# A change to a kernel

A Trainium2 kernel in Tile. Each change is traced through the code before it is run; then its result is given, and at the end why.

## The inputs

From the reference program:

~~~python
D_MODEL = 1024
BATCH = 1
SEQ = 1024
DEPTH = 1
DEC_BATCH = 8
DEC_SEQ = 8
PAST_LEN = 8192
PAGE_SIZE = 128
BRANCH_W = D_MODEL // 2
N_BRANCH = 3
N_POOL_GROUPS = 4
POOL_WINDOWS = (2, 4, 8, 16)
POOL_GROUP_W = BRANCH_W // N_POOL_GROUPS
POOL_BUF = max(POOL_WINDOWS) - 1
CONV_WIDTH = 31
CONV_BUF = CONV_WIDTH - 1
N_MEM = 256
N_XHEADS = 4
XHEAD_DIM = BRANCH_W // N_XHEADS
N_IN_SLICES = 7
IN_COLS = N_IN_SLICES * BRANCH_W + N_BRANCH * D_MODEL
EPS = 1e-6
kernel_name = "hybrid_pool_conv_memattn_decoder_step"
_drawn_inputs = setup_inputs
def setup_inputs(seed: int = 0) -> dict:
    key = jax.random.key(seed)
    ks = jax.random.split(key, 24)
    f = jnp.float32
    W = BRANCH_W
    nrm = lambda k, shape, s: jax.random.normal(k, shape, f) * s
    return {
        "x_prompt": nrm(ks[0], (BATCH, SEQ, D_MODEL), 1.0),
        "x_sample": nrm(ks[1], (DEC_BATCH, DEC_SEQ, D_MODEL), 1.0),
        "state_pool": nrm(ks[2], (DEPTH, DEC_BATCH, POOL_BUF, W), 1.0),
        "state_conv": nrm(ks[3], (DEPTH, DEC_BATCH, CONV_BUF, W), 0.5),
        "cache_mem_k": nrm(ks[4], (DEPTH, DEC_BATCH, N_MEM, N_XHEADS, XHEAD_DIM), 1.0),
        "cache_mem_v": nrm(ks[5], (DEPTH, DEC_BATCH, N_MEM, N_XHEADS, XHEAD_DIM), 1.0),
        "mem_prompt": nrm(ks[6], (BATCH, N_MEM, D_MODEL), 1.0),
        "norm_pre": 1.0 + nrm(ks[7], (DEPTH, D_MODEL), 0.05),
        "norm_post": 1.0 + nrm(ks[8], (DEPTH, D_MODEL), 0.05),
        "mem_norm": 1.0 + nrm(ks[9], (DEPTH, D_MODEL), 0.05),
        "w_mem_kv": nrm(ks[10], (DEPTH, D_MODEL, 2 * W), D_MODEL ** -0.5),
        "w_in": nrm(ks[11], (DEPTH, D_MODEL, IN_COLS), D_MODEL ** -0.5),
        "pool_w": nrm(ks[12], (DEPTH, N_POOL_GROUPS, POOL_GROUP_W, POOL_GROUP_W), POOL_GROUP_W ** -0.5),
        "pool_scale": 1.0 + nrm(ks[13], (DEPTH, W), 0.1),
        "conv_w": nrm(ks[14], (DEPTH, CONV_WIDTH, W), CONV_WIDTH ** -0.5),
        "conv_b": nrm(ks[15], (DEPTH, W), 0.02),
        "conv_ln_g": 1.0 + nrm(ks[16], (DEPTH, W), 0.05),
        "conv_ln_b": nrm(ks[17], (DEPTH, W), 0.02),
        "w_branch": nrm(ks[18], (DEPTH, N_BRANCH, W, D_MODEL), W ** -0.5),
        "w_out": nrm(ks[19], (DEPTH, D_MODEL, D_MODEL), D_MODEL ** -0.5),
    }
def setup_inputs(seed=0):
    import zlib
    import numpy as np
    out = dict(_drawn_inputs(seed))
    spreads = {}
    factors = {'conv_b': 3.39, 'conv_ln_b': 7.128}
    for name, (base, spread) in spreads.items():
        noise = np.random.default_rng([zlib.crc32(name.encode()), seed]).standard_normal(out[name].shape)
        drawn = base * np.exp(spread * noise) if base else spread * noise
        out[name] = __import__('jax').numpy.asarray(drawn.astype(out[name].dtype))
    for name, factor in factors.items():
        out[name] = (out[name] * factor).astype(out[name].dtype)
    return out
~~~

## The kernel

This version passes the check below. Parts that the changes do not touch are left out, as marked.

~~~python
import concourse.bass as bass
import concourse.tile as tile
from concourse import mybir
from concourse.masks import make_identity
from concourse._compat import with_exitstack
F32 = mybir.dt.float32
F16 = mybir.dt.float16
AF = mybir.ActivationFunctionType
ALU = mybir.AluOpType
AX = mybir.AxisListType
P = 128
D = 1024
KT = D // P
S = 1024
DB = 8
DS = 8
NS = DB * DS
T = S + NS
W = 512
WT = W // P
NMEM = 256
H = 4
HD = 128
WINS = (2, 4, 8, 16)
PB = 15
CW = 31
CB = CW - 1
EPS = 1e-6
TOK = [(0, 364), (364, 364), (728, 360)]
HALF = S // 2
NQ = 24
LN_AT = 39
LDPR = (9, 3)
NWS = 7
RATES = [(1.1, 2.2), (1, 1.4), (0.9, 1), (1, 1.2), (2.3, 1.4), (1.1, 1.8), (0.8, 0.9), (1.3, 0.2), (0.8, 1)]
CONV_PINNED = 1
WAIT = "wait"
WS = 16.0
GATE0 = 7 * W
@with_exitstack
def hybrid_layer_kernel(ctx, tc, i, o):
    nc = tc.nc
    cst = ctx.enter_context(tc.tile_pool(name="cst", bufs=1))
    sb = ctx.enter_context(tc.tile_pool(name="sb", bufs=1))
    psp = ctx.enter_context(tc.tile_pool(name="psp", bufs=4, space=bass.MemoryType.PSUM))
    cnt = [0]
    def nm(p):
        cnt[0] += 1
        return f"{p}{cnt[0]}"
    def pm():
        return psp.tile([P, 512], F32, tag="pm", bufs=4, name=nm("pm"))
    def pb():
        return psp.tile([P, 512], F32, tag="pb", bufs=4, name=nm("pb"))
    def Q(shape, dt=F32):
        return sb.tile(shape, dt, tag="Q", bufs=NQ, name=nm("q"))
    def half(shape=(P, HALF), dt=F32):
        return sb.tile(list(shape), dt, tag="half", bufs=5, name=nm("h"))
    def tiny(shape, dt=F32):
        return sb.tile(shape, dt, tag="tiny", bufs=24, name=nm("t"))
    def hilo(src, hi, lo, scale=1.0, eng=None):
        nc.scalar.activation(hi, src, AF.Copy, scale=scale)
        if isinstance(scale, float) and scale == 1.0:
            (eng or nc.vector).tensor_tensor(lo, src, hi, ALU.subtract)
        else:
            nc.vector.scalar_tensor_tensor(lo, src, scale, hi, ALU.mult, ALU.subtract)
    def mm3(out, wx, start=True, stop=True, partial=False, pinned=False):
        n = len(wx)
        for j, (wh, wl, xh, xl) in enumerate(wx):
            ins = nc.tensor.matmul(out, wh, xh, start=start and j == 0, stop=False, skip_group_check=partial)
            if pinned and j == 0:
                tc.keep_in_program_order(ins)
            nc.tensor.matmul(out, wh, xl, start=False, stop=False, skip_group_check=partial)
            nc.tensor.matmul(out, wl, xh, start=False, stop=stop and j == n - 1, skip_group_check=partial)
    jobs, rest = [], []
    conv_q = []
    def job_step():
        for queue in (jobs, rest):
            for _ in range(len(queue)):
                if not queue:
                    break
                g = queue.pop(0)
                try:
                    said = next(g)
                except StopIteration:
                    continue
                queue.insert(1, g)
                if said is not WAIT:
                    return
    def drain_jobs():
        while jobs or rest:
            job_step()
    ready = {}
    def until(what, bi):
        def f():
            while ready.get((what, bi), 0) < WT:
                job_step()
        return f
    def now(what, bi, n=1):
        ready[what, bi] = ready.get((what, bi), 0) + n
    def conv_step(n):
        for _ in range(min(n, len(conv_q))):
            conv_q.pop(0)()
    ident = cst.tile([P, P], F32, name="ident")
    make_identity(nc, ident)
    ones = cst.tile([P, P], F32, name="ones")
    nc.gpsimd.memset(ones, 1.0)
    meanw = cst.tile([P, P], F32, name="meanw")
    nc.gpsimd.memset(meanw, 1.0 / W)
    eps = cst.tile([P, 1], F32, name="eps")
    nc.gpsimd.memset(eps, EPS)
    nc.scalar.activation(tiny([P, 1]), eps, AF.Sqrt)
    def newton(s, v, shape, sc=1.0):
        p, n = shape
# ... lines 114 to 116 left out
        if n == 1:
            nc.vector.scalar_tensor_tensor(t, r, v, r, ALU.mult, ALU.mult)
        else:
            nc.vector.tensor_tensor(t, r, r, ALU.mult)
            nc.vector.tensor_tensor(t, t, v, ALU.mult)
        nc.vector.tensor_scalar(t, t, -0.5, 1.5, ALU.mult, ALU.add)
        nc.vector.scalar_tensor_tensor(r, r, sc, t, ALU.mult, ALU.mult)
        return r
    def rstd_of(ss, inv_n, sc=1.0):
        p, n = ss.shape
        s = tiny([P, n])[:p]
        nc.scalar.activation(s, ss, AF.Sqrt, scale=inv_n, bias=eps[:p])
        v = tiny([P, n])[:p]
        nc.vector.tensor_scalar(v, ss, inv_n, EPS, ALU.mult, ALU.add)
        return newton(s, v, (p, n), sc)
    def load(src, rows, eng=None):
        x = Q([P, D])
        (eng or nc.sync).dma_start(out=x[:rows], in_=src)
        return x[:rows]
    def rstds(xs):
        ss = tiny([P, len(xs)])[: xs[0].shape[0]]
        for t, x in enumerate(xs):
            nc.scalar.activation(junk[: x.shape[0]], x, AF.Square, accum_out=ss[:, t : t + 1])
        return rstd_of(ss, 1.0 / D)
    BO = cst.tile([P, 7, 2, 4, HALF], F16, name="BO")
    junk = BO[:, 6].rearrange("p a k n -> p (a k n)")[:, : 2 * D].bitcast(F32)
    xt = [load(i["x_prompt"][0, t * P : (t + 1) * P, :], P) for t in range(2)]
    gpr = half((8, P))
    nc.sync.dma_start(out=gpr, in_=i["norm_pre"].rearrange("a (r c) -> (a r) c", c=P))
    xt += [load(i["x_prompt"][0, t * P : (t + 1) * P, :], P) for t in range(2, 4)]
    raw0 = {}
    def new_ws():
        return sb.tile([P, 2, 4, P], F16, tag="ws", bufs=NWS, name=nm("ws"))
    def new_raw():
        return sb.tile([P, 4, 2 * P], F32, tag="raw", bufs=4, name=nm("raw"))
    def load_pair(kh, c0):
        raw = new_raw()
        src = i["w_in"][0, kh * HALF : (kh + 1) * HALF, c0 : c0 + 2 * P]
        nc.sync.dma_start(out=raw, in_=src.rearrange("(k p) c -> p k c", p=P))
        return raw
    FIRST = 3 * W
    xt += [load(i["x_prompt"][0, t * P : (t + 1) * P, :], P) for t in range(4, 8)]
    raw0 = [load_pair(kh, FIRST) for kh in range(2)]
    xt += [load(i["x_prompt"][0, t * P : (t + 1) * P, :], P) for t in range(8, 8)]
    xs = load(i["x_sample"].rearrange("b s d -> (b s) d"), NS)
    mems = [load(i["mem_prompt"][0, t * P : (t + 1) * P, :], P) for t in range(2)]
    par = half((P, P))
    rows = [("mem_norm", 8), ("pool_scale", 4), ("conv_b", 4), ("conv_ln_g", 4), ("conv_ln_b", 4)]
    r0 = 0
    for name, n in rows:
        nc.sync.dma_start(out=par[r0 : r0 + n, :], in_=i[name].rearrange("a (r c) -> (a r) c", c=P))
        r0 += n
    cwr = half((CW * WT, P))
    nc.sync.dma_start(out=cwr, in_=i["conv_w"].rearrange("a j (r c) -> (a j r) c", c=P))
    B11, B21, B22, T1, T2, T3, T4 = range(7)
    BS = cst.tile([P, 2, KT, NS], F16, name="BS")
    g_pre = cst.tile([P, KT], F32, name="g_pre")
    def scale_x(xs, r, act):
        for t, x in enumerate(xs):
            if act:
                nc.scalar.activation(x, x, AF.Copy, scale=r[:, t : t + 1])
            else:
                nc.vector.tensor_scalar(x, x, r[:, t : t + 1], None, ALU.mult)
    def flip(k, t, bank=pb):
        p = bank()
        for c, x in enumerate(xt[4 * t : 4 * t + 4]):
            nc.tensor.transpose(p[:, c * P : (c + 1) * P], x[:, k * P : (k + 1) * P], ident)
        return p, g_pre[:, k : k + 1]
    def bo(n, k):
        return BO[:, n, 0, k, :], BO[:, n, 1, k, :]
    sg0, mem = {}, {}
    def startup():
        p = pb()
        nc.tensor.transpose(p[:, :KT], gpr, ident[:KT, :KT])
        nc.vector.tensor_copy(g_pre, p[:, :KT])
        w0 = [new_ws() for _ in range(4)]
        hx = [Q([P, 2, HALF]) for _ in range(4)]
        def first_w(j):
            hilo(raw0[j // 2][:, :, (j % 2) * P : (j % 2 + 1) * P], w0[j][:, 0], w0[j][:, 1], WS)
        r = rstds(xt[0:4])
        ps = [flip(k, 0, pb if k < 4 else pm) for k in range(KT - 1)]
        dg = half()
        for t in range(4):
            nc.vector.tensor_scalar(dg[:, t * P : (t + 1) * P], ident, r[:, t : t + 1], None, ALU.mult)
        p = pm()
        for t in range(4):
            nc.tensor.matmul(p[:, t * P : (t + 1) * P], ones, dg[:, t * P : (t + 1) * P], start=True, stop=True)
        rb = half()
        nc.scalar.activation(rb, p, AF.Copy)
        ps.append(flip(KT - 1, 0))
        first_w(0)
        rs_ = []
        for k in range(KT):
            p, gk = ps[k]
            f = hx[k % 4][:, k // 4, :]
            nc.vector.scalar_tensor_tensor(f, p, gk, rb, ALU.mult, ALU.mult)
            hilo(f, *bo(B11 if k < 4 else B21, k % 4), eng=nc.gpsimd if k % 2 else None)
            if k == 2:
                first_w(2)
            if k in (3, 7):
                rs_.append(rstds(xt[k + 1 - k // 4 * 2 : k + 3 - k // 4 * 2]))
        xs_r = rstds([xs])
        mem["r"] = rstds(mems)
        sg0.update({r: Q([P, T]) for r in range(2)})
        def first(r, t0, ops):
            p = pm()
            for kh in range(2):
                w, n = w0[2 * kh + r], ops[kh]
                mm3(p, [(w[:, 0, k, :], w[:, 1, k, :], n(k)[0], n(k)[1]) for k in range(4)], kh == 0, kh == 1)
            nc.scalar.activation(sg0[r][:, t0 : t0 + HALF], p, AF.Sigmoid, scale=1.0 / WS)
        first(0, 0, [lambda k: bo(B11, k), lambda k: bo(B21, k)])
        scale_x(xt[4:6], rs_[0], True)
        scale_x(xt[6:8], rs_[1], False)
        first_w(1)
        first_w(3)
        b12 = [Q([P, 2, 2, HALF], F16) for _ in range(2)]
        tq = [Q([P, 2, HALF]) for _ in range(4)]
        def second_half(k):
            p, gk = flip(k, 1)
            nc.vector.scalar_tensor_tensor(tq[k][:, 0], p, gk, hx[k][:, 0], ALU.mult, ALU.subtract)
            hilo(p, b12[k // 2][:, 0, k % 2], b12[k // 2][:, 1, k % 2], gk)
            p, gk = flip(k + 4, 1)
            nc.vector.scalar_tensor_tensor(tq[k][:, 1], p, gk, tq[k][:, 0], ALU.mult, ALU.subtract)
            hilo(p, *bo(B22, k), gk)
            hilo(tq[k][:, 0], *bo(T1, k), eng=nc.gpsimd)
        second_half(0)
        yield
        first(1, 0, [lambda k: bo(B11, k), lambda k: bo(B21, k)])
        yield
        for k in range(1, 4):
            second_half(k)
            yield
        for k in range(4):
            hilo(tq[k][:, 1], *bo(T2, k))
        for r in range(2):
            first(r, HALF, [lambda k: (b12[k // 2][:, 0, k % 2], b12[k // 2][:, 1, k % 2]), lambda k: bo(B22, k)])
            for k in (2 * r, 2 * r + 1):
                t3, t4 = half(), half()
                nc.gpsimd.tensor_tensor(t3, tq[k][:, 1], hx[k][:, 0], ALU.subtract)
                nc.gpsimd.tensor_tensor(t4, hx[k][:, 1], tq[k][:, 1], ALU.subtract)
                hilo(t3, *bo(T3, k))
                hilo(t4, *bo(T4, k), eng=nc.gpsimd)
            if r:
                break
            nc.vector.tensor_scalar(xs, xs, xs_r, None, ALU.mult)
            p = pb()
            for k in range(KT):
                nc.tensor.transpose(p[:, k * NS : (k + 1) * NS], xs[:, k * P : (k + 1) * P], ident[:NS, :NS])
            hs_ = half()
            nc.vector.tensor_tensor(
                hs_.rearrange("p (k n) -> p k n", k=KT), p.rearrange("p (k n) -> p k n", k=KT),
                g_pre.unsqueeze(2).to_broadcast([P, KT, NS]), ALU.mult)
            hilo(hs_, BS[:, 0].rearrange("p k n -> p (k n)"), BS[:, 1].rearrange("p k n -> p (k n)"))
        p = pm()
        for r in range(2):
            for kh in range(2):
# ... lines 273 to 275 left out
    def mem_kv():
        memT = [Q([P, 2, KT // 2, NMEM], F16) for _ in range(2)]
        for t, m in enumerate(mems):
            nc.vector.tensor_scalar(m, m, mem["r"][:, t : t + 1], None, ALU.mult)
        def wload(hf, kp):
            raw = Q([P, 2, W])
            src = i["w_mem_kv"][0, kp * 2 * P : (kp + 1) * 2 * P, hf * W : (hf + 1) * W]
            nc.sync.dma_start(out=raw, in_=src.rearrange("(k p) c -> p k c", p=P))
            return raw
        yield
        for k in range(0, KT, 2):
            p = pb()
            for kk in range(2):
                for t, m in enumerate(mems):
# ... lines 290 to 297 left out
        for hf in range(2):
            pkv = [pb(), pb()]
            nxt = wload(hf, 0)
            for kp in range(4):
# ... lines 302 to 307 left out
                for kk in range(2):
                    k = 2 * kp + kk
                    for m in range(2):
                        sl = slice(m * P, (m + 1) * P)
                        mh, ml = (memT[k // 4][:, part, k % 4, sl] for part in range(2))
                        mm3(pkv[m], [(mh, ml, w[:, 0, kk], w[:, 1, kk])], start=k == 0, stop=k == KT - 1)
            kv = Q([P, 2, W])
            for m in range(2):
                nc.scalar.activation(kv[:, m, :], pkv[m], AF.Copy, scale=1.0 / WS)
            nc.sync.dma_start(out=o["mem_v" if hf else "mem_k"][0, 0].rearrange("(m p) h d -> p m (h d)", p=P), in_=kv)
            yield
            if hf:
# ... lines 320 to 322 left out
            for h in range(0, H, 2):
                p = pb()
                for a in range(2):
                    for m in range(2):
# ... lines 327 to 333 left out
    us = cst.tile([P, WT, DB, CB + DS], F32, name="us")
    es = cst.tile([P, WT, DB, PB + DS], F32, name="es")
    corr = cst.tile([P, WT, 16], F32, name="corr")
    pws = cst.tile([P, 2, WT, P], F16, name="pws")
    def states():
# ... lines 339 to 342 left out
        nc.sync.dma_start(out=stp, in_=i["state_pool"][0].rearrange("b r c -> (b r) c"))
        pwr = Q([P, WT, P])
        nc.sync.dma_start(out=pwr, in_=i["pool_w"][0].rearrange("g c d -> c g d"))
        yield
        for ch in range(WT):
            p = pb()
            for a in range(2):
                nc.tensor.transpose(p[:, a * 120 : (a + 1) * 120], stc[:, a, ch * P : (ch + 1) * P], ident[:120, :120])
            nc.scalar.activation(us[:, ch, :, :CB], p[:, :240].rearrange("p (b j) -> p b j", b=DB), AF.Copy)
            if ch % 2:
                yield
        p = pb()
        for g in range(WT):
            nc.tensor.transpose(p[:, g * 120 : (g + 1) * 120], stp[:, g * P : (g + 1) * P], ident[:120, :120])
        nc.scalar.activation(es[:, :, :, :PB], p[:, :480].rearrange("p (g b j) -> p g b j", g=WT, b=DB), AF.Copy)
        nc.gpsimd.memset(corr, 1.0)
        for g, win in enumerate(WINS):
# ... lines 360 to 368 left out
    def mm_op(out, w, n, start, stop, pinned=False):
        mm3(out, [(w[:, 0, k, :], w[:, 1, k, :], BO[:, n, 0, k, :], BO[:, n, 1, k, :]) for k in range(4)], start, stop, True, pinned)
    def mm_smp(out, w, kh, start, stop):
        mm3(out, [(w[:, 0, k, :], w[:, 1, k, :], BS[:, 0, 4 * kh + k, :], BS[:, 1, 4 * kh + k, :]) for k in range(4)], start, stop)
    early = {}
    def pair(c0, dest, block, smp, sc=1.0 / WS, src=None, late=False):
        v = {}
        def ldw(kh):
            def f():
                v["raw", kh] = load_pair(kh, c0)
            return f
        def A(r, kh):
            return src(r, kh) if src else v["raw", kh][:, :, r * P : (r + 1) * P]
        def sop(name, a, b, op):
            out = sb.tile([P, 4, P], F32, tag="sr", bufs=3, name=nm("sr"))
            v[name] = [out[:, k] for k in range(4)] if src else out
            for x, y, z in zip(v[name], a, b) if src else [(out, a, b)]:
                nc.gpsimd.tensor_tensor(x, y, z, op)
        def spl(name, what):
            w = v["w", name] = new_ws()
            if src:
                for k, x in enumerate(what()):
                    hilo(x, w[:, 0, k], w[:, 1, k], 1.0)
            else:
                hilo(what(), w[:, 0], w[:, 1], WS)
        def post(dst, ps, base):
            nc.vector.scalar_tensor_tensor(dst, ps, sc, base, ALU.mult, ALU.add)
        def prep_a11():
            spl("a11", lambda: A(0, 0))
        def prep0():
            if not ahead:
                prep_a11()
            sop("s1", A(1, 0), A(1, 1), ALU.add)
            sop("s2", v["s1"], A(0, 0), ALU.subtract)
        def prep1():
            spl("s1", lambda: v["s1"])
            sop("s4", A(0, 1), v["s2"], ALU.subtract)
        def prep2():
            spl("s2", lambda: v["s2"])
            sop("s3", A(0, 0), A(1, 0), ALU.subtract)
        def prep3():
            spl("a12", lambda: A(0, 1))
        def prep4():
            spl("s3", lambda: v["s3"])
        def prep5():
            spl("a22", lambda: A(1, 1))
            if smp:
                spl("a21", lambda: A(1, 0))
        def prep6():
            spl("s4", lambda: v["s4"])
        def kept(name, ps):
            v[name] = half()
            nc.scalar.activation(v[name], ps, AF.Copy, scale=sc)
        def m0():
            v["b"] = pm()
            mm_op(v["b"], v["w", "a11"], B11, True, False)
        def e0():
            kept("p1", v["b"])
        def m1():
            v["d"] = pm()
            mm_op(v["d"], v["w", "s1"], T1, True, False)
        def m2():
            mm_op(v["b"], v["w", "s2"], T2, False, False)
        def e2():
            kept("u2", v["b"])
        def m3():
            v["a"] = pm()
            mm_op(v["a"], v["w", "a12"], B21, True, True, bool(src) and not late)
        def e3():
            c = dest(0, 0)
            post(c, v["a"], v["p1"])
            block(0, 0, c, None)
        def m4():
            mm_op(v["b"], v["w", "s3"], T3, False, False)
        def e4():
            kept("u3", v["b"])
            c = dest(1, HALF)
            post(c, v["d"], v["u3"])
            block(1, HALF, c, None)
        def m5():
            if smp:
                v["s"] = pm()
                mm_smp(v["s"][:, :NS], v["w", "a11"], 0, True, False)
                mm_smp(v["s"][:, :NS], v["w", "a12"], 1, False, True)
                mm_smp(v["s"][:, NS : 2 * NS], v["w", "a22"], 1, True, False)
                mm_smp(v["s"][:, NS : 2 * NS], v["w", "a21"], 0, False, True)
            mm_op(v["b"], v["w", "a22"], T4, False, True)
        def e5():
            for r in range(2) if smp else ():
                smp(r, v["s"][:, r * NS : (r + 1) * NS])
            block(1, 0, v["b"], sc)
        def m6():
            mm_op(v["d"], v["w", "s4"], B22, False, True)
        def e6():
            c = dest(0, HALF)
            post(c, v["d"], v["u2"])
            block(0, HALF, c, None)
        ahead = not stages
        preps = [prep0, prep1, prep2, prep3, prep4, prep5, prep6]
        mms = [m0, m1, m2, m3, m4, m5, m6]
        evs = [e0, None, e2, e3, e4, e5, e6]
        loads = [] if src else [ldw(0), ldw(1)]
        if late:
            preps = [None, *preps[:5], lambda: (prep5(), prep6())]
        if ahead:
            early.update(
                load=[*loads], first=lambda: (prep_a11(), m0(), e0()),
                second=lambda: (prep3(), m3()))
            loads, preps[3], mms[0], evs[0], mms[3] = [], None, None, None, None
        for j in range(7):
            stages.append([loads if j == 0 else [], preps[j], mms[j], evs[j], [], *rate])
    def after(f):
        stages[-1][4].append(f)
    U, Y = [None] * WT, [None] * WT
    def logistic(dst, src, scale, near_exp):
        if near_exp:
            nc.scalar.activation(dst, src, AF.Tanh, scale=0.5 * scale)
            nc.vector.tensor_scalar(dst, dst, 0.5, 0.5, ALU.mult, ALU.add)
        else:
            nc.scalar.activation(dst, src, AF.Sigmoid, scale=scale)
    def sig_pair(c0, tiles, near_exp=False):
        def tile_of(r):
            if r not in tiles:
                tiles[r] = Q([P, T])
            return tiles[r]
        def dest(r, t0):
            return tile_of(r)[:, t0 : t0 + HALF]
        def block(r, t0, ap, scale):
            logistic(dest(r, t0), ap, scale or 1.0, near_exp)
        def smp(r, ap):
            logistic(tile_of(r)[:, S:], ap, 1.0 / WS, near_exp)
        pair(c0, dest, block, smp)
    def val_pair(ch0, sg):
        def dest(r, t0):
            ch = ch0 + r
            if U[ch] is None:
                U[ch] = Q([P, CB + S])
                nc.gpsimd.memset(U[ch][:, :CB], 0.0)
            return U[ch][:, CB + t0 : CB + t0 + HALF]
        def block(r, t0, ap, scale):
            g = sg[r][:, t0 : t0 + HALF]
            if scale:
                nc.vector.scalar_tensor_tensor(dest(r, t0), ap, scale, g, ALU.mult, ALU.mult)
            else:
                nc.gpsimd.tensor_tensor(ap, ap, g, ALU.mult)
        def smp(r, ap):
            v = lambda z: z.rearrange("p (b s) -> p b s", b=DB)
            nc.vector.scalar_tensor_tensor(us[:, ch0 + r, :, CB:], v(ap), 1.0 / WS, v(sg[r][:, S:]), ALU.mult, ALU.mult)
        pair(2 * W + ch0 * P, dest, block, smp)
    def conv_tap(ch, j):
        def f():
            if j == 0:
                Y[ch] = Q([P, T])
            wj = cw[:, ch, j : j + 1]
            acc, src = Y[ch][:, :S], U[ch][:, j : j + S]
            if j == 0:
                ins = nc.vector.tensor_scalar(acc, src, wj, c_b[:, ch : ch + 1], ALU.mult, ALU.add)
            else:
                ins = nc.vector.scalar_tensor_tensor(acc, src, wj, acc, ALU.mult, ALU.add)
            if CONV_PINNED:
                tc.keep_in_program_order(ins)
        return f
    def conv_samples(ch):
        for b0 in range(0, DB, 4):
            src = us[:, ch, b0 : b0 + 4, :DS]
            src = bass.AP(src.tensor, src.offset, [*src.ap, (1, CW)])
            pr = Q([P, 4, DS, CW])
            nc.gpsimd.tensor_tensor(pr, src, cw[:, ch, :].unsqueeze(1).unsqueeze(1).to_broadcast([P, 4, DS, CW]), ALU.mult)
            yield
            r = tiny2([P, NS])[:, : 4 * DS]
            nc.vector.tensor_reduce(r, pr.rearrange("p b s j -> p (b s) j"), AX.X, ALU.add)
            nc.vector.tensor_scalar(Y[ch][:, S + b0 * DS : S + (b0 + 4) * DS], r, c_b[:, ch : ch + 1], None, ALU.add)
    def tails(name, ch0, prompt, smp, n):
        tl = half((P, 2, 2 * P))
        p = pb()
        cps = []
        for r in range(2):
            c = tiny2([P, NS])
            nc.gpsimd.tensor_copy(c.rearrange("p (b s) -> p b s", b=DB), smp(ch0 + r))
            cps.append(c)
        yield
        for r in range(2):
            nc.tensor.transpose(p[:n, r * P : (r + 1) * P], prompt(ch0 + r), ident)
            nc.tensor.transpose(p[:NS, 256 + r * P : 256 + (r + 1) * P], cps[r], ident)
        nc.scalar.activation(tl[:n, 0, :], p[:n, :256], AF.Copy)
        nc.scalar.activation(tl[:NS, 1, :], p[:NS, 256:], AF.Copy)
        cs = slice(ch0 * P, (ch0 + 2) * P)
        nc.sync.dma_start(out=o[name + "_p"][0, 0, :, cs], in_=tl[:n, 0, :])
        nc.sync.dma_start(out=o[name + "_s"][0][:, n - DS :, cs], in_=tl[:NS, 1, :])
        yield
    def tiny2(shape, dt=F32):
        return sb.tile(shape, dt, tag="tiny2", bufs=2, name=nm("v"))
    def conv_pair(ch0):
        if ch0:
            sg = {}
            sig_pair(3 * W + ch0 * P, sg, True)
        else:
            sg = sg0
        val_pair(ch0, sg)
        def then():
            rest.append(tails("conv", ch0, lambda ch: U[ch][:, S:], lambda ch: us[:, ch, :, CB:], CB))
            for ch in (ch0, ch0 + 1):
                conv_q.extend(conv_tap(ch, j) for j in range(CW))
                conv_q.append(lambda ch=ch: rest.append(conv_samples(ch)))
        after(then)
    def silu_pair(c0, tiles, near_exp=False):
        x = {}
        def tile_of(r):
            if r not in tiles:
                tiles[r] = Q([P, T])
            return tiles[r]
        def dest(r, t0):
            x[r, t0] = half()
            return x[r, t0]
        def block(r, t0, ap, scale):
            d = tile_of(r)[:, t0 : t0 + HALF]
            logistic(d, ap, scale or 1.0, near_exp)
            if scale:
                nc.vector.scalar_tensor_tensor(d, ap, scale, d, ALU.mult, ALU.mult)
            else:
                nc.gpsimd.tensor_tensor(d, ap, d, ALU.mult)
        def smp(r, ap):
            d = tile_of(r)[:, S:]
            logistic(d, ap, 1.0 / WS, near_exp)
            nc.vector.scalar_tensor_tensor(d, ap, 1.0 / WS, d, ALU.mult, ALU.mult)
        pair(c0, dest, block, smp)
    X = [[None] * WT for _ in range(3)]
    qsc = HD**-0.5
    def q_pair(h0, q):
        def dest(r, t0):
            return half()
        def put(r, t0, n, ap, scale):
            if r not in q:
                q[r] = Q([P, 2, T], F16)
            hilo(ap, q[r][:, 0, t0 : t0 + n], q[r][:, 1, t0 : t0 + n], scale or 1.0, nc.gpsimd)
        def block(r, t0, ap, scale):
            put(r, t0, HALF, ap, scale)
        def smp(r, ap):
            put(r, S, NS, ap, qsc / WS)
        pair(5 * W + h0 * P, dest, block, smp, qsc / WS)
    def softmax_rows(pst, n, pr):
        nm_ = tiny([P, n])
        nc.vector.tensor_reduce(nm_, pst, AX.X, ALU.max, negate=True)
        sm = tiny([P, n])
        for a in range(n):
            nc.scalar.activation(pr[:, a, :], pst[:, a, :], AF.Exp, bias=nm_[:, a : a + 1], accum_out=sm[:, a : a + 1])
        rr = tiny([P, n])
        nc.vector.reciprocal(rr, sm)
        for a in range(n):
            nc.vector.tensor_scalar(pr[:, a, :], pr[:, a, :], rr[:, a : a + 1], None, ALU.mult)
    def head(h, q, sx):
        hs = slice(h * HD, (h + 1) * HD)
        for tg in range(2):
# ... lines 622 to 625 left out
            for tp in range(2):
                p = pb().rearrange("p (a m) -> p a m", a=2)
                for a in range(2):
                    tk = (tg * 4 + tp * 2 + a) * P
                    mm3(p[:, a, :], [(q[:, 0, tk : tk + P], q[:, 1, tk : tk + P], kT[:, 0, h, :], kT[:, 1, h, :])])
                softmax_rows(p, 2, prs[:, tp * 2 : tp * 2 + 2, :])
            yield
            pT = Q([P, 2, 2, HALF], F16)
            for c in range(2):
                p = pb()
                for tt in range(4):
                    nc.tensor.transpose(p[:, tt * P : (tt + 1) * P], prs[:, tt, c * P : (c + 1) * P], ident)
# ... lines 638 to 641 left out
            vS = mem["vS"]
            p = pb()
            mm3(p, [(vS[:, 0, c, hs], vS[:, 1, c, hs], pT[:, 0, c, :], pT[:, 1, c, :]) for c in range(2)])
            if X[2][h] is None:
                X[2][h] = Q([P, 2, T], F16)
            ts = slice(tg * HALF, (tg + 1) * HALF)
            xg = sx[h % 2][:, ts]
            nc.vector.tensor_tensor(xg, p, xg, ALU.mult)
# ... lines 650 to 654 left out
    sxs = cst.tile([P, H, NS], F32, name="sxs")
# ... lines 656 to 658 left out
        def then():
            if not qb:
                qb[0] = Q([P, 2, DB, H, H * DS], F16)
                nc.gpsimd.memset(qb[0], 0.0)
            for r in range(2):
                h = h0 + r
                for part in range(2):
                    nc.gpsimd.tensor_copy(
                        qb[0][:, part, :, h, h * DS : (h + 1) * DS], q[r][:, part, S:].rearrange("p (b s) -> p b s", b=DB))
                jobs.append(head(h, q[r], sx))
        after(then)
        silu_pair(6 * W + h0 * P, sx, True)
        def gates():
            sx["done"] = True
            for r in range(2):
                nc.gpsimd.tensor_copy(sxs[:, h0 + r, :], sx[r][:, S:])
        after(gates)
    def sample_attention():
        oS = pb()
        q = qb[0]
        def kload(b):
            kr = Q([P, 2, W])
            nc.sync.dma_start(out=kr, in_=i["cache_mem_k"][0, b].rearrange("(m p) h d -> p m (h d)", p=P))
            return kr
        def vload(b):
            vr = Q([P, 2, W])
            nc.sync.dma_start(out=vr, in_=i["cache_mem_v"][0, b].rearrange("(m p) h d -> p m (h d)", p=P))
            return vr
        kr = kload(0)
        for bg in range(2):
            sc = pb()
            for b4 in range(4):
                b = bg * 4 + b4
                nxt = kload(b + 1) if b4 < 3 else vload(bg * 4)
                kb = Q([P, 2, H, NMEM], F16)
                for hp in range(0, H, 2):
                    p = pb()
                    for a in range(2):
                        for m in range(2):
# ... lines 698 to 706 left out
            yield
            p = pb()
            for c in range(2):
                nc.tensor.transpose(p[:, c * P : (c + 1) * P], pr[:, 0, c * P : (c + 1) * P], ident)
            pT = half((P, 2, 2, P), F16)
            hilo(p[:, :256], *(pT[:, part].rearrange("p c t -> p (c t)") for part in range(2)))
            for b4 in range(4):
                b = bg * 4 + b4
                nxt = vload(b + 1) if b4 < 3 else (kload(bg * 4 + 4) if bg == 0 else None)
                vb = Q([P, 2, 2, W], F16)
                hilo(vr, vb[:, 0], vb[:, 1], eng=nc.gpsimd)
# ... lines 718 to 726 left out
        for h in range(H):
            hilo(sxs[:, h, :], X[2][h][:, 0, S:], X[2][h][:, 1, S:])
        now("samples", 2, WT)
        yield
    E = [None] * WT
    def pin_pair(g0):
        def dest(r, t0):
            g = g0 + r
            if E[g] is None:
                E[g] = Q([P, PB + S])
                nc.gpsimd.memset(E[g][:, :PB], 0.0)
            return E[g][:, PB + t0 : PB + t0 + HALF]
        def block(r, t0, ap, scale):
            if scale:
                nc.scalar.activation(dest(r, t0), ap, AF.Copy, scale=scale)
        def smp(r, ap):
            nc.scalar.activation(es[:, g0 + r, :, PB:], ap.rearrange("p (b s) -> p b s", b=DB), AF.Copy, scale=1.0 / WS)
        pair(g0 * P, dest, block, smp)
    def pool_groups(g0, sp):
        for r in range(2):
# ... lines 747 to 750 left out
            while wid < win:
                nx, nxs = Q([P, ne]), sb.tile([P, ns], F32, tag="esn", bufs=2, name=nm("esn"))
                f = 2 * wid - 1
                nc.gpsimd.tensor_tensor(nx[:, f:], cur[:, f:], cur[:, wid - 1 : wid - 1 + ne - f], ALU.add)
                nc.gpsimd.tensor_tensor(nxs[:, f:], cus[:, f:], cus[:, wid - 1 : wid - 1 + ns - f], ALU.add)
                cur, cus, wid = nx, nxs, 2 * wid
                yield
# ... lines 758 to 769 left out
            for t0, n in TOK:
                p = pb()
                ts = slice(t0, t0 + n)
                mm3(p[:, :n], [(pws[:, 0, g, :], pws[:, 1, g, :], mixd[:, 0, ts], mixd[:, 1, ts])])
# ... lines 774 to 779 left out
    def pool_pair(g0):
        sp = {}
        pin_pair(g0)
        def then():
            rest.append(tails("pool", g0, lambda g: E[g][:, S:], lambda g: es[:, g, :, PB:], PB))
            jobs.append(pool_groups(g0, sp))
        after(then)
        silu_pair(W + g0 * P, sp)
        after(lambda: sp.update(done=True))
    done = {}
    def layer_norm():
        blocks = [(0, HALF), (HALF, HALF), (S, NS)]
        ntt = S // P + 1
        var = cst.tile([P, ntt], F32, name="var")
        nc.vector.memset(var, 1.0)
        def chan_add(srcs, n):
            a, b = half(), half()
            nc.gpsimd.tensor_tensor(a[:, :n], srcs[0], srcs[1], ALU.add)
            nc.gpsimd.tensor_tensor(b[:, :n], srcs[2], srcs[3], ALU.add)
            nc.gpsimd.tensor_tensor(a[:, :n], a[:, :n], b[:, :n], ALU.add)
            return a
        for t0, n in blocks:
            ys = [Y[ch][:, t0 : t0 + n] for ch in range(WT)]
            a = chan_add(ys, n)
            yield
            yield
            p = pb()
            nc.tensor.matmul(p[:, :n], meanw, a[:, :n], start=True, stop=True)
            for y in ys:
                nc.vector.tensor_tensor(y, y, p[:, :n], ALU.subtract)
            yield
            acc = half()
            for ch, y in enumerate(ys):
                sq = acc if ch == 0 else half()
                nc.scalar.activation(sq[:, :n], y, AF.Square)
                if ch:
                    nc.gpsimd.tensor_tensor(acc[:, :n], acc[:, :n], sq[:, :n], ALU.add)
            yield
            yield
            p = pb()
            for c in range(0, n, P):
                m = min(P, n - c)
                tt = (t0 + c) // P
                nc.tensor.matmul(p[:m, tt : tt + 1], acc[:, c : c + m], ones[:, :1], start=True, stop=True)
            m, tt, nt = min(P, n), t0 // P, (n + P - 1) // P
            nc.vector.tensor_scalar(var[:m, tt : tt + nt], p[:m, tt : tt + nt], 1.0 / W, EPS, ALU.mult, ALU.add)
            yield
        sd = tiny([P, ntt])
# ... lines 828 to 831 left out
        for t0, n in blocks:
            p = pb()
            for c in range(0, n, P):
                m = min(P, n - c)
                tt = (t0 + c) // P
                dg = half()
                nc.vector.tensor_scalar(dg[:m, :m], ident[:m, :m], rs[:m, tt : tt + 1], None, ALU.mult)
                nc.tensor.matmul(p[:, c : c + m], ones[:m, :], dg[:m, :m], start=True, stop=True)
            for ch in range(WT):
                y = Y[ch][:, t0 : t0 + n]
                nc.vector.tensor_tensor(y, y, p[:, :n], ALU.mult)
            yield
        for ch in range(WT):
            y = Y[ch]
            for t0, n in blocks:
                yb = y[:, t0 : t0 + n]
                sg = half()
                nc.scalar.activation(sg[:, :n], yb, AF.Sigmoid, scale=ln_g[:, ch : ch + 1], bias=ln_b[:, ch : ch + 1])
                nc.vector.tensor_scalar(yb, yb, ln_g[:, ch : ch + 1], ln_b[:, ch : ch + 1], ALU.mult, ALU.add)
                nc.gpsimd.tensor_tensor(yb, yb, sg[:, :n], ALU.mult)
            yield
# ... lines 853 to 871 left out
    M = [None] * KT
    def merge(bi, first, last):
        for dp in range(KT // 2):
            sg = {}
            sig_pair(GATE0 + bi * D + dp * 2 * P, sg)
# ... lines 877 to 879 left out
            def ld(dp=dp, v=v):
                v["raw"] = new_raw()
                src = i["w_branch"][0, bi, :, dp * 2 * P : (dp + 1) * 2 * P]
                nc.sync.dma_start(out=v["raw"], in_=src.rearrange("(k p) c -> p k c", p=P))
            def prep(r, v=v):
                w = v[r] = new_ws()
                hilo(v["raw"][:, :, r * P : (r + 1) * P], w[:, 0], w[:, 1], WS)
            order = [(r, tn) for r in range(2) for tn in range(3)]
            if dp in (0, KT // 2 - 1):
                order = [(0, 0), (0, 1), (1, 0), (1, 1), (0, 2), (1, 2)]
            for nth, (r, tn) in enumerate(order):
                t0, n = TOK[tn]
                def mm(r=r, t0=t0, n=n, v=v, tn=tn):
                    p = v["p", r, tn] = pb()
                    w = v[r]
                    ts = slice(t0, t0 + n)
                    mm3(p[:, :n], [(w[:, 0, k, :], w[:, 1, k, :], X[bi][k][:, 0, ts], X[bi][k][:, 1, ts]) for k in range(WT)])
                def ev(r=r, t0=t0, n=n, v=v, tn=tn, d=dp * 2 + r, sg=sg):
                    p, g = v["p", r, tn][:, :n], sg[r][:, t0 : t0 + n]
                    nc.vector.scalar_tensor_tensor(g, p, 1.0 / WS, g, ALU.mult, ALU.mult)
                    if last and d >= KT - 2:
                        nc.vector.tensor_tensor(M[d][:, t0 : t0 + n], M[d][:, t0 : t0 + n], g, ALU.add)
                    elif tn == 2 and first:
                        M[d] = sg[r]
                    elif tn == 2:
                        nc.gpsimd.tensor_tensor(M[d], M[d], sg[r], ALU.add)
                pr = (lambda r=r, prep=prep: prep(r)) if tn == 0 else None
                stages.append([[ld] if nth == 0 else [], pr, mm, ev, [], *rate])
                if dp == 0 and nth == 3:
                    after(until("samples", bi))
# ... lines 910 to 920 left out
    def ln_start():
        conv_step(len(conv_q))
        drain_jobs()
        jobs.append(layer_norm())
    def after_ln():
        stages[-LN_AT][4].append(ln_start)
    for section, r in zip(sections, RATES):
        rate[:] = r
        section()
    last_pair = len(stages) - 13
    WO = [None] * KT
    gp = {}
    def wo_load(k):
        def f():
            WO[k] = Q([P, D]) if k < 4 else new_raw().rearrange("p a b -> p (a b)")
            nc.sync.dma_start(out=WO[k], in_=i["w_out"][0, k * P : (k + 1) * P, :])
        return f
    def wo_split(n, kh, ch):
        for k in range(4):
            hilo(WO[4 * kh + k][:, ch * HALF : (ch + 1) * HALF], *bo(n, k), WS)
    def wo_less(kh, ch, a, b):
        for k in range(4):
            x, y, z = (WO[4 * q + k][:, c * HALF : (c + 1) * HALF] for q, c in ((kh, ch), a, b))
            nc.gpsimd.tensor_tensor(x, y, z, ALU.subtract)
    for k in range(KT):
        stages[last_pair + (-3 + k if k < 4 else k - 4)][4].append(wo_load(k))
    for s, f in [
        (0, lambda: (wo_split(B11, 0, 0), wo_less(0, 1, (0, 1), (0, 0)))),
# ... lines 949 to 957 left out
    def x_of(tt):
        m = min(P, T - tt * P)
        x = Q([P, D])[:m]
        src = i["x_prompt"][0, tt * P : tt * P + m, :] if tt < S // P else i["x_sample"].rearrange("b s d -> (b s) d")
        nc.sync.dma_start(out=x, in_=src)
        return x
    xo = {}
    def load_x(*tts):
        def f():
            if not gp:
                gp[0] = Q([P, D])
                nc.sync.dma_start(out=gp[0], in_=i["norm_post"][0:1, :].to_broadcast([P, D]))
            for tt in tts:
                xo[tt] = x_of(tt)
        return f
    class Rows:
        def __init__(self, tt):
            self.tt, self.m, self.halves = tt, min(P, T - tt * P), 0
            self.y, self.ss = Q([P, D])[: self.m], tiny([P, 2])[: self.m]
        def part(self, hf_, ap, sc):
# ... lines 978 to 980 left out
            if self.halves == 2:
                st = tiny([P, 1])[:m]
                nc.vector.tensor_tensor(st, self.ss[:, 0:1], self.ss[:, 1:2], ALU.add)
            nc.vector.scalar_tensor_tensor(self.y[:, cs], ap, sc, gp[0][:m, cs], ALU.mult, ALU.mult)
            if self.halves < 2:
                return
            rr, tt = rstd_of(st, 1.0 / D), self.tt
            dst = o["y_p"][0, tt * P : tt * P + m, :] if tt < S // P else o["y_s"].rearrange("b s d -> (b s) d")
            for hf_ in range(2):
                cs = slice(hf_ * W, (hf_ + 1) * W)
                nc.vector.scalar_tensor_tensor(self.y[:, cs], self.y[:, cs], rr, xo[tt][:, cs], ALU.mult, ALU.add)
                nc.sync.dma_start(out=dst[:, cs], in_=self.y[:, cs])
    def out_pair(t):
        rows = {}
        def of(r):
            if r not in rows:
                rows[r] = Rows(t + 4 * r)
            return rows[r]
        def dest(r, c0):
            return of(r).y[:, c0 : c0 + HALF]
        def block(r, c0, ap, scale):
            of(r).part(c0 // HALF, ap, scale or 1.0)
        pair(None, dest, block, None, src=lambda r, kh: [
            M[4 * kh + k][:, (t + 4 * r) * P : (t + 4 * r + 1) * P] for k in range(4)], late=t == 0)
    smp_out = {}
    def samples_split():
        w = smp_out["x"] = new_ws().rearrange("p a k n -> p (a k n)").rearrange("p (a k n) -> p a k n", a=2, k=KT)
        for k in range(KT):
            hilo(M[k][:, S:], w[:, 0, k], w[:, 1, k])
    def samples_products():
        w = smp_out["x"]
        p = smp_out["p"] = pb()
        for d in range(KT):
            cs = slice(d % 4 * P, (d % 4 + 1) * P)
            ops = [(B11, 0), (B21, 1)] if d < 4 else [(B11, 0), (T1, 0), (B22, 1)]
            mm3(p[:, d * NS : (d + 1) * NS], [
                (BO[:, n, 0, k, cs], BO[:, n, 1, k, cs], w[:, 0, 4 * kh + k], w[:, 1, 4 * kh + k])
                for n, kh in ops for k in range(4)])
    def samples_out():
        ys = smp_out["y"] = half()
        nc.scalar.activation(ys, smp_out["p"], AF.Copy, scale=1.0 / WS)
    def samples_turn():
        rows = Rows(8)
        for hf_ in range(2):
            p = pb()
            for d in range(WT):
                c = (hf_ * WT + d) * NS
                nc.tensor.transpose(p[:NS, d * P : (d + 1) * P], smp_out["y"][:, c : c + NS], ident)
            rows.part(hf_, p[:NS], 1.0)
# ... lines 1030 to 1036 left out
    at = len(stages) - 29
# ... lines 1038 to 1047 left out
    for _ in start:
        pass
    pps = pb()
    nc.tensor.transpose(pps[:, :r0], par[:r0, :], ident[:r0, :r0])
    nc.tensor.transpose(pps[:, 128 : 128 + CW * WT], cwr, ident[: CW * WT, : CW * WT])
    parT = cst.tile([P, r0], F32, name="parT")
    nc.vector.tensor_copy(parT, pps[:, :r0])
    g_mem = parT[:, 0:8]
    p_sc, c_b, ln_g, ln_b = (parT[:, 8 + 4 * j : 12 + 4 * j] for j in range(4))
    psc = cst.tile([P, WT], F32, name="psc")
    nc.vector.tensor_scalar(psc, p_sc, 1.0 / WS, None, ALU.mult)
    cw = cst.tile([P, WT, CW], F32, name="cw")
    nc.vector.tensor_copy(cw.rearrange("p r j -> p j r"), pps[:, 128 : 128 + CW * WT].rearrange("p (j r) -> p j r", r=WT))
    jobs.append(states())
    jobs.append(mem_kv())
    LD, PR = LDPR
# ... lines 1064 to 1087 left out
_INS = ["x_prompt", "x_sample", "state_pool", "state_conv", "cache_mem_k", "cache_mem_v", "mem_prompt", "norm_pre",
        "norm_post", "mem_norm", "w_mem_kv", "w_in", "pool_w", "pool_scale", "conv_w", "conv_b", "conv_ln_g",
        "conv_ln_b", "w_branch", "w_out"]
_OUTS = [("y_p", (1, S, D)), ("y_s", (DB, DS, D)), ("pool_p", (1, 1, PB, W)), ("conv_p", (1, 1, CB, W)),
         ("mem_k", (1, 1, NMEM, H, HD)), ("mem_v", (1, 1, NMEM, H, HD)), ("pool_s", (1, DB, PB, W)),
         ("conv_s", (1, DB, CB, W))]
def kernel(**inputs):
# ... lines 1095 to 1097 left out
    nc = bacc.Bacc("TRN2", target_bir_lowering=False, num_devices=1, dynamic_dma_scratch_size=1024)
    arrays, ins, outs = {}, {}, {}
    for name in _INS:
        a = np.ascontiguousarray(inputs[name])
        arrays[f"in_{name}"] = a
        ins[name] = nc.dram_tensor(f"in_{name}", a.shape, mybir.dt.from_np(a.dtype), kind="ExternalInput").ap()
    for name, shape in _OUTS:
        outs[name] = nc.dram_tensor(f"out_{name}", shape, F32, kind="ExternalOutput").ap()
    with tile.TileContext(nc, schedule_with_timeline_sim=True) as tc:
        hybrid_layer_kernel(tc, ins, outs)
    r = run_bass_kernel_spmd(nc, [arrays], core_ids=[0])
    return tuple(r.results[0][f"out_{name}"] for name, _ in _OUTS)
~~~

## The check

Each version is built for the chip and then run in the instruction-level simulator with its race detector on. The run must end, and the outputs must be finite and agree with the reference within bounds. A version can fail by a data race, a semaphore race, a deadlock, NaN or inf, wrong values, a read of memory that it has not written, or a refusal by the build. The simulator fills memory that was never written with NaN and refuses most reads of bytes that still belong to an earlier tile. Tile gives a tile its slot at its first write; tiles of one tag take their slots in the order in which the code first writes them, while other ready work may be reordered; a deadlock over slots is found when the kernel is built.

## Change 1, to the kernel above

~~~diff
--- before.py
+++ after.py
@@ -29,10 +29,10 @@
 TOK = [(0, 364), (364, 364), (728, 360)]
 HALF = S // 2
 NQ = 24
-LN_AT = 39
+LN_AT = 16
 LDPR = (9, 3)
 NWS = 7
-RATES = [(1.1, 2.2), (1, 1.4), (0.9, 1), (1, 1.2), (2.3, 1.4), (1.1, 1.8), (0.8, 0.9), (1.3, 0.2), (0.8, 1)]
+RATES = [(0.9, 2.2), (0.9, 1.4), (0.9, 1), (0.9, 1.2), (0.8, 1.4), (0.6, 1.8), (0.72, 0.9), (0, 1.3), (0, 1)]
 CONV_PINNED = 1
 WAIT = "wait"
 WS = 16.0
@@ -48,9 +48,9 @@
         cnt[0] += 1
         return f"{p}{cnt[0]}"
     def pm():
-        return psp.tile([P, 512], F32, tag="pm", bufs=4, name=nm("pm"))
+        return psp.tile([P, 512], F32, tag="pm", bufs=3, name=nm("pm"))
     def pb():
-        return psp.tile([P, 512], F32, tag="pb", bufs=4, name=nm("pb"))
+        return psp.tile([P, 512], F32, tag="pb", bufs=3, name=nm("pb"))
     def Q(shape, dt=F32):
         return sb.tile(shape, dt, tag="Q", bufs=NQ, name=nm("q"))
     def half(shape=(P, HALF), dt=F32):
@@ -479,7 +479,7 @@
             stages.append([loads if j == 0 else [], preps[j], mms[j], evs[j], [], *rate])
     def after(f):
         stages[-1][4].append(f)
-    U, Y = [None] * WT, [None] * WT
+    U, Y, conv_acc = [None] * WT, [None] * WT, {}
     def logistic(dst, src, scale, near_exp):
         if near_exp:
             nc.scalar.activation(dst, src, AF.Tanh, scale=0.5 * scale)
@@ -518,13 +518,16 @@
     def conv_tap(ch, j):
         def f():
             if j == 0:
-                Y[ch] = Q([P, T])
+                conv_acc[ch] = psp.tile([P, S], F32, tag="pc", bufs=1, name=nm("pc"))
             wj = cw[:, ch, j : j + 1]
-            acc, src = Y[ch][:, :S], U[ch][:, j : j + S]
+            acc, src = conv_acc[ch], U[ch][:, j : j + S]
             if j == 0:
                 ins = nc.vector.tensor_scalar(acc, src, wj, c_b[:, ch : ch + 1], ALU.mult, ALU.add)
+            elif j < CW - 1:
+                ins = nc.vector.scalar_tensor_tensor(acc, src, wj, acc, ALU.mult, ALU.add)
             else:
-                ins = nc.vector.scalar_tensor_tensor(acc, src, wj, acc, ALU.mult, ALU.add)
+                Y[ch] = Q([P, T])
+                ins = nc.vector.scalar_tensor_tensor(Y[ch][:, :S], src, wj, acc, ALU.mult, ALU.add)
             if CONV_PINNED:
                 tc.keep_in_program_order(ins)
         return f
~~~

### Trace

1. The diff, hunk by hunk.
 - `LN_AT` 39 → 16: `after_ln` attaches `ln_start` to `stages[-16]` instead of `stages[-39]`.
 - `RATES`: nine pairs of pacing numbers, copied into `rate` and carried in each stage record.
 - `pm()` and `pb()`: PSUM tags "pm" and "pb" go from 4 slots to 3 each, shape [128, 512] F32.
 - A new dict `conv_acc` beside `U` and `Y`.
 - `conv_tap`: a new PSUM tag "pc", one slot of [128, 1024] F32. Taps 0 to 29 accumulate there. Tap 30 writes `Y[ch][:, :S]`, and `Y[ch] = Q([P, T])` moves from tap 0 to tap 30.

2. PSUM space. One bank is 2 KiB per partition and there are 8. "pm" takes 3 × 2048 = 6144 bytes, "pb" takes 6144, "pc" takes 1024 × 4 = 4096. The sum is 16384 bytes, exactly 16 KiB. The pool's default `bufs=4` is overridden on every tag printed. The space fits with nothing to spare.

3. Operands of the new taps. Tap 0 is `tensor_scalar(acc, src, wj, c_b...)`: SBUF input, PSUM output, F32. Taps 1 to 29 read `src` from SBUF and `acc` from PSUM. The Trainium skill's PSUM page allows VectorE at most one tensor input from PSUM and requires 4-byte writes; there is one such input and it is F32. The pointer scalar `wj` is in SBUF and does not count. The access spans two banks; the one-bank limit is stated for a matmul output, not for VectorE. Input and output of taps 1 to 29 are the same elements in the same order, so there is no shifted overlap. The operands are legal as far as the rules go.

4. Who writes `Y` before it is read? `then` in `conv_pair` queues taps 0..30 for `ch`, then the lambda that appends `conv_samples(ch)`. That generator writes `Y[ch][:, S + ...]`, and it is appended only after tap 30 has been popped from `conv_q`, so `Y[ch]` is a tile by then. Columns 0..1023 are written by tap 30, columns 1024..1087 by two sample groups of 32. `ln_start` first runs `conv_step(len(conv_q))` and then `drain_jobs()`, so `layer_norm` finds all four `Y` entries. This holds wherever `LN_AT` puts the hook, provided the last conv pair's `then` ran earlier; the section list is left out.

5. Slot of "pc". Channel 0 holds it from tap 0 to tap 30, and channel 1 takes it at its own tap 0. The taps are queued channel by channel, and each is held in program order on VectorE. Tap 30 of channel 0 precedes tap 0 of channel 1, so one slot is enough here. Tap 30 needs a "Q" slot, whose supply depends on other users; the old code needed the same slot 30 taps earlier.

6. "pm" inside `pair`. `m0` takes "b", `m1` "d", `m3` "a", `m5` "s". With three slots b, d, a fill all. Does "s" ever get one? `a` is last read in `e3` by `post(c, v["a"], v["p1"])`, which reads only the product and `p1`, not "s". The order in which the driver interleaves `mms` and `evs` is left out, but nothing in `e3` depends on `m5`, so the printed dependencies give no cycle here.

7. "pm" and "pb" in `startup`, which has its own use of both tags. In code order:
 - `p = pb()` holds the transpose of `gpr`; `tensor_copy(g_pre, p[:, :KT])` reads it and frees it.
 - `ps = [flip(k, 0, pb if k < 4 else pm) for k in range(KT - 1)]`, k = 0..6. k = 0, 1, 2, 3 take "pb" tiles; k = 4, 5, 6 take "pm" tiles.
 - `p = pm()`, written by the four matmuls `ones` × `dg`.
 - `rb = half()`, `nc.scalar.activation(rb, p, AF.Copy)`.
 - `ps.append(flip(KT - 1, 0))`, a "pb" tile.
 - The loop over k, whose only read of each flipped bank is `scalar_tensor_tensor(f, p, gk, rb, ALU.mult, ALU.mult)`.

8. Counting "pm" there with the old four slots: flips 4, 5, 6 take slots 0, 1, 2 and the broadcast product takes slot 3. It is written, `rb` is copied out, and the loop then frees everything. The old count is exactly four.

9. The same with three slots: flips 4, 5, 6 take slots 0, 1, 2. The fourth "pm" tile gets its slot at its first write, the matmul with t = 0, so that matmul must wait until flip 4, 5 or 6 is released. What releases flip 4? Its reader at k = 4, which takes `rb` as its second tensor operand. `rb` is written only by the activation that reads the fourth "pm" tile. So matmul → slot of flip 4 → read of flip 4 → `rb` → activation → matmul. The circle is closed, and flips 5 and 6 have the same reader with the same `rb`.

10. Can reordering break it? The broadcast matmuls could be ready before the flips, since `dg` needs only `r`. But tiles of one tag are first written in code order, so the fourth "pm" tile comes after flips 4, 5 and 6. Could an earlier "pm" tile change the count? It could only occupy more. Could the flips themselves be stopped? That leaves the fourth tile behind them as well.

11. Counting "pb" on its own: flips 0, 1, 2 take the three slots after the `gpr` tile is freed. Flip 3 waits for flip 0, whose reader needs `rb` too. If "pm" had room, `rb` could be made and flip 0 would free its slot, so this is a delay that hangs on the same `rb`. It is not a separate circle in the tile dependencies.

12. Is `startup` run at all? The line defining `start` is left out, but `for _ in start: pass` drains it, `g_pre`, `sg0` and `mem["r"]` are filled only inside `startup`, and every later section reads them. The circle lies before the first `yield`.

13. The remaining changes. `RATES` with a leading 0 leaves the pacing to the driver, whose lines are left out; `ln_start` drains `conv_q` anyway. `LN_AT` moves `layer_norm` later; its consumers are guarded through `until`, at least for the printed `merge`.

14. Weighing. The conv accumulator is legal and ordered, and the banks add up to eight. The slot circle in `startup` depends on no timing and no left-out line: four "pm" tiles must be live together and only three slots exist. It comes at the start of the kernel and is met while the build assigns slots. The forecast is a deadlock over the "pm" slots, before any numerical result can be produced.

Verdict before the run: it deadlocks (chance of passing: 2 in 100).

### Result

The version deadlocked.

~~~text
DeadlockException: Deadlock detected!
Tile pb37_167 (needed by I-168, InstMatmult from kernel.py::183) is waiting for a slot of tag 'pb' of pool 'psp' (bufs=3); all of that tag's slots are held by pb34_152, pb35_157, pb36_162.
Tile pm42_192 (needed by I-193, InstMatmult from kernel.py::203) is waiting for a slot of tag 'pm' of pool 'psp' (bufs=3); all of that tag's slots are held by pm38_172, pm39_177, pm40_182.
Tile raw146_855 (needed by I-856, InstDMACopy from kernel.py::155) is waiting for a slot of tag 'raw' of pool 'sb' (bufs=4); all of that tag's slots are held by raw104_630, raw105_632, raw18_121, raw19_123.
Tile ws108_639 (needed by I-640, InstActivation from kernel.py::61) is waiting for a slot of tag 'ws' of pool 'sb' (bufs=7); all of that tag's slots are held by ws106_634, ws21_128, ws22_129, ws23_130, ws24_131, ws77_372, ws82_408.
Tile sr138_797 (needed by I-798, InstTensorTensor from kernel.py::386) is waiting for a slot of tag 'sr' of pool 'sb' (bufs=3); all of that tag's slots are held by sr103_628, sr107_637, sr109_642.
If the tiles on a line above must be live at the same time, raise bufs= for their tag or give some of them another tag.
  line 1109, in kernel: with tile.TileContext(nc, schedule_with_timeline_sim=True) as tc:
~~~

## Trying a fix

Steps 9 and 11 found this: pm42 is the broadcast product, pm38 to pm40 are flips 4 to 6, and pb37 is flip 3 behind flips 0 to 2. To hold every flip emitted before `rb` plus the product in the six slots, only five flips may precede it.

~~~diff
--- before.py
+++ after.py
@@ -195,5 +195,5 @@
             hilo(raw0[j // 2][:, :, (j % 2) * P : (j % 2 + 1) * P], w0[j][:, 0], w0[j][:, 1], WS)
         r = rstds(xt[0:4])
-        ps = [flip(k, 0, pb if k < 4 else pm) for k in range(KT - 1)]
+        ps = [flip(k, 0, pb if k < 3 else pm) for k in range(5)]
         dg = half()
         for t in range(4):
@@ -204,5 +204,5 @@
         rb = half()
         nc.scalar.activation(rb, p, AF.Copy)
-        ps.append(flip(KT - 1, 0))
+        ps.extend(flip(k, 0, pb if k == KT - 1 else pm) for k in range(5, KT))
         first_w(0)
         rs_ = []
~~~

Flips 0 to 2 fill "pb", flips 3 and 4 plus the product fill "pm", so `rb` waits for no flip to be released. Flips 5 to 7 then reuse released slots, and `ps` keeps its order. The 16 KiB total is unchanged. The risk is a hidden second circle: `sample_attention` holds `oS` and `sc`, `mem_kv` holds two "pb" tiles, and the late `Y` tiles compete for "Q" under partly unprinted driver lines. The printed uses fit. Chance of passing: 80 in 100.

The patched version passed the check.

The build orders the whole kernel and the check passes, so the circle is cured and the feared second one did not appear. The patch was not run on a chip. It gives up the early transposes of flips 5 and 6, which now follow the product in code. All of change 1 stays. Making the product before every flip would be another place to mend. The forecast's "Q" risk rested on left-out driver lines.

## Why change 1 failed

Tiles that must be live together in one tag must not outnumber its bufs, where live together means the tiles whose release waits for a value, plus the tile of that tag, first written after them, which the making of that value still needs. The rule comes from the code and from how Tile hands out slots. Before the change, `bufs=4` on each tag exactly held the four flips in "pb", and the three flips plus the product in "pm".

On a chip. The build stops while the instructions are being ordered, so no program exists and nothing reaches a chip.

The trace in hindsight. Steps 7 to 9 decided it, and step 11 rightly makes "pb" a dependent wait.

Step 10 is false: "The broadcast matmuls could be ready before the flips". The flips need `xt[0:4]` and `ident`; `dg` also needs `rstds(xt[0:4])`, so by data the flips are ready first. The conclusion stands.

Step 12 is false: "every later section reads them". `pool_pair` and `out_pair` read none of `g_pre`, `sg0`, `mem["r"]`; the circle does not need this.

Step 13's guard through `until` rests partly on left-out lines, as does step 12's `start`. The patched version keeps the three-slot tags, the conv accumulator, `RATES` and `LN_AT`, so together these pass the simulator's check.

To carry over. When a change lowers a tag's bufs, count in every user of that tag, start-up code included, the tiles whose release depends on a value that still needs another slot of the same tag after them, add the slots that this value needs, and compare the sum with the new bufs.
